# Two transformer layers with attention, a gated feed-forward and routed experts

A Trainium2 kernel in raw Bass, and a series of changes to it. Each change is traced through the code, then its result is given.

The sync engine streams weight pieces into the seven places of `ring`, and the scalar and vector engines split each quarter into a high part in `w_hi` and a remainder in `w_lo`, so that the tensor engine can form each product from three matmuls. The first layer runs two kinds of attention heads and a feed-forward in chunks; the second runs latent attention and then eight experts with up to three spare slots for experts holding more than `CAP` tokens. The vector engine computes the routing, gpsimd fills the spare slots, and a runtime loop over `slots` gathers tokens, runs gate, up and down, and adds the result into `xres`. Every engine has its own instruction stream, and counted semaphores such as `arrived`, `hi_ready`, `lo_ready`, `quarter_used`, `route_ready` and `e_added` order them.

## The inputs

The reference program's inputs, by name, type and shape:

~~~text
x: float32 [1, 256, 1024]
ev_attn_norm: float32 [1, 1024]
ev_w_in: float32 [1, 1024, 2304]
ev_a_q_norm: float32 [1, 64]
ev_a_k_norm: float32 [1, 64]
ev_a_sinks: float32 [1, 8]
ev_b_q_norm: float32 [1, 64]
ev_b_k_norm: float32 [1, 64]
ev_b_rel_bias: float32 [1, 8, 513]
ev_w_out: float32 [1, 1024, 1024]
ev_ffn_norm: float32 [1, 1024]
ev_w_gate: float32 [1, 1024, 2816]
ev_w_up: float32 [1, 1024, 2816]
ev_w_down: float32 [1, 2816, 1024]
od_attn_norm: float32 [1, 1024]
od_w_dq: float32 [1, 1024, 384]
od_q_a_norm: float32 [1, 384]
od_w_uq: float32 [1, 384, 1536]
od_w_dkv: float32 [1, 1024, 288]
od_kv_a_norm: float32 [1, 256]
od_w_ukv: float32 [1, 256, 2048]
od_q_norm: float32 [1, 96]
od_k_norm: float32 [1, 96]
od_w_o: float32 [1, 1024, 1024]
od_ffn_norm: float32 [1, 1024]
od_router: float32 [1, 1024, 8]
od_e_gate: float32 [1, 8, 1024, 3584]
od_e_up: float32 [1, 8, 1024, 3584]
od_e_down: float32 [1, 8, 3584, 1024]
~~~

## The kernel

This version passes the check below. Parts that the changes do not touch are left out, as marked.

~~~python
from contextlib import ExitStack
import numpy as np
import concourse.bass as bass
from concourse import mybir
ALU = mybir.AluOpType
ACT = mybir.ActivationFunctionType
AX = mybir.AxisListType
F32 = mybir.dt.float32
F32R = mybir.dt.float32r
I32 = mybir.dt.int32
P = 128
D = 1024
KD = D // P
SEQ = 256
TB = SEQ // P
CHUNK = 64
EPS = 1e-6
NEG = -1e30
HD = 64
A_HEADS, A_KV, B_HEADS = 8, 2, 8
IN_W = 2304
MAX_REL = 256
C_HEADS, C_NOPE, C_ROPE, C_V = 16, 64, 32, 64
C_QK = C_NOPE + C_ROPE
Q_LORA, KV_LORA = 384, 256
D_FF = 2816
N_EXP = 8
E_FF = 3584
CAP = 128
OVER = 3
SLOTS = N_EXP + OVER
NW = 512
RING = 7
PIECE = KD * NW
SPLITS = 4
QUARTER = PIECE // 4
LEAD = SPLITS
HEADS0 = A_HEADS + B_HEADS
HEADS = HEADS0 + C_HEADS
KBUFS = 4
LANES = 128 + 256
A_Q, A_K, A_V, B_Q, B_K, B_V = 0, 512, 640, 768, 1280, 1792
C_ID, C_TRI, C_IOTA, C_DIST, C_MASK, C_ROT = 0, 128, 256, 384, 768, 1152
C_ALL = C_ROT + TB * 2 * C_ROPE
# ... lines 45 to 63 left out
def plan(w, last):
    pieces, quarters = [], []
    def add(stage, src, nk, n, place, kind="", c=0):
        per = 2 if n <= NW else 1
        first = len(quarters)
        for k in range(0, nk, per):
            quarters.append((len(pieces), k, min(per, nk - k)))
        pieces.append(dict(stage=stage, src=src, nk=nk, n=n, place=place, kind=kind, c=c, per=per,
                           q0=first, q1=len(quarters)))
    def cols(ap, c0, n):
        return ap[0, :, c0:c0 + n].rearrange("(k p) n -> p k n", p=P)
    for j, c0 in enumerate(range(0, IN_W, NW)):
# ... lines 76 to 99 left out
def expert_order():
    order = []
    n = E_FF // NW
    for c in range(n):
        order += [("gate", c), ("up", c)]
        order += [("down", c - 1)] * (c > 0) + [("down", c)] * (c == n - 1)
    return order
def trunk(nc, a, out, last=4):
# ... lines 108 to 112 left out
    NQ = len(quarters)
    order = expert_order()
    EQ = 4 * len(order)
    NCH = E_FF // NW
# ... lines 117 to 121 left out
    with ExitStack() as ctx:
        def sb(name, shape, dt=F32):
            return ctx.enter_context(nc.sbuf_tensor(name, shape, dt))
        def sem(name):
            return ctx.enter_context(nc.semaphore(name))
# ... lines 127 to 156 left out
        NORM = 66
        G_QA, G_KVA, G_AQ, G_AK, G_BQ, G_BK, G_CQ, G_CK = 24, 27, 29, 30, 31, 32, 33, 34
# ... lines 159 to 170 left out
        kr_t = acf[:, 0:2 * C_ROPE].rearrange("p (m n) -> p m n", m=4)
        bias0 = scratch[:, 4608:4608 + B_HEADS * P].rearrange("p (h n) -> p h n", h=B_HEADS)
        bias1 = scratch[:, 5632:5632 + 2 * B_HEADS * P].rearrange("p (h n) -> p h n", h=B_HEADS)
        lat = y[:, 0:TB * Q_LORA].rearrange("p (t n) -> p t n", t=TB)
        lkv = gsf[:, 0:TB * (KV_LORA + C_ROPE)].rearrange("p (t n) -> p t n", t=TB)
        bank = [ctx.enter_context(nc.psum_tensor(f"bank{i}", [P, NW], F32)) for i in range(8)]
        arrived = [sem(f"arrived{i}") for i in range(RING)]
        hi_ready = sem("hi_ready")
        lo_ready = sem("lo_ready")
        quarter_used = sem("quarter_used")
        x_loaded = [sem("x_loaded_0"), sem("x_loaded_1")]
        consts_loaded = sem("consts_loaded")
        tables_loaded = sem("tables_loaded")
        rows_cleared = sem("rows_cleared")
        rows_loaded = sem("rows_loaded")
        gains_loaded = sem("gains_loaded")
        ones_set = sem("ones_set")
# ... lines 188 to 246 left out
        def sources(g):
# ... lines 248 to 258 left out
            return (lambda t: qc[:, t, c * C_QK:(c + 1) * C_QK],
                    lambda t: kbuf[:, g % KBUFS, t, :],
                    lambda t: kv[:, t, c * 128 + C_NOPE:(c + 1) * 128], C_QK)
        def o_place(dst, g):
            m = g % HEADS0
            r = 64 * (m % 2)
            return dst[r:r + 64, m // 2, :]
        def o_psum(g):
            r = 64 * (g % 2)
            return bank[6 + g % 2][r:r + 64, 0:SEQ]
        if last >= 4:
# ... lines 270 to 304 left out
            e_aT_lo = sem("e_aT_lo")
            e_added = sem("e_added")
            e_once = sem("e_once")
        NORM_OF = {"in": 0, "dq": 2, "dkv": 2}
        X_ADDS = {0: 0, 1: 4, 2: 8, 3: 12}
        block = ctx.enter_context(nc.Block())
        @block.sync
        def _(sp):
            sp.dma_start(cst[:, 0:C_DIST], const[:, 0:C_DIST]).then_inc(consts_loaded, 16)
            for half in range(2):
                cols = slice(half * NW, (half + 1) * NW)
                sp.dma_start(xres[:, :, cols], x_in[0].rearrange("(t p) d -> p t d", p=P)[:, :, cols])\
                  .then_inc(x_loaded[half], 16)
            sp.wait_ge(rows_cleared, 1)
            for n, name in enumerate(("ev_attn_norm", "ev_ffn_norm", "od_attn_norm", "od_ffn_norm")):
                sp.dma_start(g_rows[g_fwd[n]:g_fwd[n] + KD, :], a[name][0].rearrange("(k p) -> k p", p=P))\
                   .then_inc(gains_loaded, 16)
            sp.dma_start(g_rows[G_QA:G_QA + 3, :], a["od_q_a_norm"][0].rearrange("(k p) -> k p", p=P))\
               .then_inc(gains_loaded, 16)
# ... lines 324 to 330 left out
            for n, p in enumerate(pieces):
                before = [m for m in range(n) if pieces[m]["place"] == p["place"]]
                if before:
                    sp.wait_ge(lo_ready, pieces[before[-1]]["q1"])
                if p["stage"] == "ffn" and p["place"] >= 5 and all(pieces[m]["stage"] != "ffn" for m in before):
                    sp.wait_ge(pv_done, HEADS0)
                dst = ring[:, p["place"], 0:p["nk"] * p["n"]].rearrange("p (k n) -> p k n", k=p["nk"])
                sp.dma_start(dst, p["src"]).then_inc(arrived[p["place"]], 16)
                if n == 0:
                    sp.dma_start(cst[:, C_DIST:], const[:, C_DIST:]).then_inc(tables_loaded, 16)
            if last >= 4:
                def load(e, i, kind, c):
                    if kind == "down":
                        src = a["od_e_down"][0, bass.ds(e, 1), c * NW:(c + 1) * NW, :].rearrange(
                            "o (k p) n -> p (o k) n", p=P)
                    else:
                        src = a["od_e_" + kind][0, bass.ds(e, 1), :, c * NW:(c + 1) * NW].rearrange(
                            "o (k p) n -> p (o k) n", p=P)
                    dst = ring[:, i % RING, :].rearrange("p (k n) -> p k n", k=src.shape[1])
                    sp.dma_start(dst, src).then_inc(arrived[i % RING], 16)
                for i, (kind, c) in enumerate(order):
                    if i < RING:
# ... lines 353 to 359 left out
                with sp.Fori(1, N_EXP) as e:
                    for i, (kind, c) in enumerate(order):
                        sp.wait_ge(lo_ready, e * EQ + (NQ + 4 * (i - RING + 1)))
                        load(e, i, kind, c)
                sp.wait_ge(route_ready, 1)
                over = sp.value_load(ids[0:1, 3:4], min_val=0, max_val=OVER)
                sp.wait_ge(spare_ready, 1)
                with sp.If(over > 0):
                    with sp.Fori(0, over) as o:
# ... lines 369 to 374 left out
                load(0, 0, *order[0])
                sp.wait_ge(e_added, slots * 4 + 4)
            else:
                sp.wait_ge(x_added, 4 * last)
            sp.dma_start(out[0].rearrange("(t p) d -> p t d", p=P), xres[:, :, :]).then_inc(stored, 16)
            sp.wait_ge(stored, 16)
        def experts_pe(pe, three, turn_norm):
# ... lines 382 to 400 left out
            pe.matmul(bank[5][:, 16:24], ones[:, :], mask(1), start=False, stop=True).then_inc(counted, 1)
            pe.wait_ge(route_ready, 1)
            over = pe.value_load(ids[0:1, 3:4], min_val=0, max_val=OVER)
            slots = over + N_EXP
            pe.wait_ge(slot_ready, 1)
            def gather():
                for k in range(KD):
                    for t in range(TB):
                        mm = pe.matmul(bank[2 + k // 4][:, (k % 4) * P:(k % 4 + 1) * P],
                                       h[:, t, k * P:(k + 1) * P], oh[:, t, 0:CAP],
                                       start=(t == 0), stop=(t == 1))
                    if k % 4 == 3:
                        mm.then_inc(gathered, 1)
            def quarter(s, q):
# ... lines 415 to 430 left out
                mm.then_inc(quarter_used, 1)
            pe.wait_ge(h_ready, 1)
            gather()
            pe.wait_ge(e_lo, 2)
            quarter(0, 0)
            with pe.Fori(0, slots) as s:
                def turn(c):
                    pe.wait_ge(e_hidden, s * NCH + (c + 1))
                    for b in range(4):
                        mm = pe.transpose(bank[6 + c % 2][:, b * P:(b + 1) * P],
                                          y[:, (c % 2) * NW + b * P:(c % 2) * NW + (b + 1) * P], ident)
                    mm.then_inc(e_turned, 1)
                for i, (kind, c) in enumerate(order):
                    if kind != "down" and c == 1:
                        pe.wait_ge(e_added, s * 4 + (1 + (kind == "up")))
                    if kind == "down":
                        pe.wait_ge(e_aT_lo, s * NCH + (c + 1))
# ... lines 448 to 452 left out
                    if kind == "gate" and c == 0:
                        pe.wait_ge(slot_ready, s + 2)
                        pe.wait_ge(e_added, s * 4 + 4)
                        for t in range(TB):
                            mm = pe.transpose(bank[7][:, t * P:(t + 1) * P], oh[:, t, CAP:2 * CAP], ident)
# ... lines 458 to 468 left out
                for t in range(TB):
                    for half in range(2):
                        pe.matmul(bank[2 + 4 * t + half][:, :], wT[:, t, :],
                                  y[:, half * NW:(half + 1) * NW], start=True, stop=True).then_inc(combined, 1)
        @block.tensor
        def _(pe):
            def three(dst, hi, lo, whi, wlo, first, final):
                pe.matmul(dst, hi, whi, start=first, stop=False)
                pe.matmul(dst, lo, whi, start=False, stop=False)
                return pe.matmul(dst, hi, wlo, start=False, stop=final)
            def product(q, dst, s_hi, s_lo):
                n, k0, kn = quarters[q]
                p = pieces[n]
# ... lines 482 to 492 left out
            def flags(p, k):
                if p["kind"] != "down":
                    return k == 0, k == p["nk"] - 1
                lastc = max(x["c"] for x in pieces if x["kind"] == "down")
                return k == 0 and p["c"] == 0, k == p["nk"] - 1 and p["c"] == lastc
            def sT(buf):
                return lambda k, t: buf[:, k, t * P:(t + 1) * P]
            def turn_norm(n):
                for b in range(4):
                    if n == 0:
                        pe.wait_ge(x_loaded[b // 2], 16)
                    else:
                        pe.wait_ge(x_added, X_ADDS[n] - 2 * TB + TB * (b // 2 + 1))
                    for kk in range(2):
                        for t in range(TB):
                            k = 2 * b + kk
                            at = kk * SEQ + t * P
                            mm = pe.transpose(bank[b][:, at:at + P], xres[:, t, k * P:(k + 1) * P], ident)
                    mm.then_inc(hT_turned, 1)
            def projection(stage, s_hi, s_lo):
                for i, c in stage_lin(stage):
                    if i >= 2:
                        prev = lin[i - 2]
                        pe.wait_ge(copied_act, prev["na"])
                        pe.wait_ge(copied_dve, prev["nd"])
                    p = pieces[c["piece"]]
                    for q in range(p["q0"], p["q1"]):
                        product(q, lambda t, half: bank[4 + 2 * (i % 2) + t], s_hi, s_lo)
# ... lines 521 to 559 left out
            def ffn():
                chunks = max(pieces[n]["c"] for n in stage_pieces("ffn")) + 1
                width = [min(NW, D_FF - c * NW) for c in range(chunks)]
                def turn(c):
                    pe.wait_ge(hidden_ready, c + 1)
                    for b in range(width[c] // P):
                        for t in range(TB):
                            at = (b % 2) * SEQ + t * P
                            mm = pe.transpose(bank[2 * (c % 2) + b // 2][:, at:at + P],
                                              act_t[:, t, b * P:(b + 1) * P], ident)
                    mm.then_inc(hidden_turned, 1)
                for n in stage_pieces("ffn"):
# ... lines 572 to 587 left out
                    if p["kind"] == "up" and c == 0 or p["kind"] == "down" and c < chunks - 2:
                        turn(c if p["kind"] == "up" else c + 1)
            pe.wait_ge(consts_loaded, 16)
            pe.wait_ge(gains_loaded, 16 * 12)
            pe.transpose(bank[7][:, 0:43], g_rows[:, :], ident[0:43, 0:43]).then_inc(gains_turned, 1)
# ... lines 593 to 625 left out
                experts_pe(pe, three, turn_norm)
        def experts_act(act, norm):
            act.wait_ge(gain_row_loaded, 32)
            act.activation(aT_hi[:, 0, 0:KD * N_EXP], router, ACT.Copy)\
               .then_inc(e_once, 1)
            norm(3)
            act.activation(rt[:, 0:1], eps[:, 0:1], ACT.Exp)
            act.wait_ge(mask_ready, 1)
            act.activation(route[:, 13, 0:TB], route[:, 12, 0:TB], ACT.Exp).then_inc(e_once, 1)
            act.wait_ge(route_ready, 1)
            over = act.value_load(ids[0:1, 3:4], min_val=0, max_val=OVER)
            slots = over + N_EXP
            def take_gathered(first):
                for m in range(2):
                    act.wait_ge(gathered, first + m)
                    act.activation(hT_hi[:, 4 * m:4 * m + 4, 0:CAP],
                                   bank[2 + m][:, :].rearrange("p (a n) -> p a n", a=4), ACT.Copy)\
                       .then_inc(e_hi, 1)
# ... lines 644 to 651 left out
                def split(q):
                    i, j = q // 4, q % 4
                    if j == 0:
                        turn = i // RING + 1
                        act.wait_ge(arrived[i % RING], s * (16 * len(order) // RING) + 16 * (uses[i % RING] + turn))
                    act.wait_ge(quarter_used, s * EQ + (NQ + q - SPLITS + 1))
                    act.activation(w_hi[:, (NQ + q) % SPLITS, :], ring[:, i % RING, j * QUARTER:(j + 1) * QUARTER],
                                   ACT.Copy).then_inc(hi_ready, 1)
                def turned(c):
                    act.wait_ge(e_turned, s * NCH + (c + 1))
                    act.activation(aT_hi[:, 0:4, c % 2 * CAP:(c % 2 + 1) * CAP], bank[6 + c % 2][:, :].rearrange("p (a n) -> p a n", a=4),
                                   ACT.Copy).then_inc(e_aT_hi, 1)
# ... lines 664 to 674 left out
                    if kind == "gate" and c:
                        turned(c - 1)
                act.wait_ge(quarter_used, s * EQ + (NQ + EQ))
                act.activation(y[:, 0:NW], bank[4][:, :], ACT.Copy).then_inc(y_act, 1)
        @block.scalar
        def _(act):
            step = [0]
            def link(ins):
                step[0] += 1
                ins.then_inc(act_step, 1)
                act.wait_ge(act_step, step[0])
            split = [0]
            def split_to(q1):
                while split[0] < min(q1, NQ):
                    q = split[0]
                    n, k0, kn = quarters[q]
                    p = pieces[n]
                    if k0 == 0:
                        act.wait_ge(arrived[p["place"]], 16 * (p["turn"] + 1))
                    if q >= SPLITS:
                        act.wait_ge(quarter_used, q - SPLITS + 1)
                    m = kn * p["n"]
                    at = k0 * p["n"]
                    act.activation(w_hi[:, q % SPLITS, 0:m], ring[:, p["place"], at:at + m], ACT.Copy)\
                       .then_inc(hi_ready, 1)
                    split[0] += 1
            def load_rows():
                for dst, keys in ((bias0, P), (bias1, 2 * P)):
                    src = bass.AP(a["ev_b_rel_bias"].tensor, MAX_REL + 1 - P,
                                  [[1, P], [2 * MAX_REL + 1, B_HEADS], [1, keys]])
                    act.dma_start(dst, src).then_inc(braw_loaded, 16)
                act.dma_start(sinks[:, :], a["ev_a_sinks"].to_broadcast([P, A_HEADS])).then_inc(rows_loaded, 16)
                act.dma_start(gq[:, :], a["od_q_norm"].to_broadcast([P, C_QK])).then_inc(rows_loaded, 16)
                act.dma_start(gk[:, :], a["od_k_norm"].to_broadcast([P, C_QK])).then_inc(rows_loaded, 16)
            def norm(n):
                if n == 0:
                    act.wait_ge(gain_cols_ready, 1)
                for k in range(KD):
                    if k % 2 == 0:
                        act.wait_ge(hT_turned, 4 * n + k // 2 + 1)
                    act.activation(hT_hi[:, k, :], bank[k // 2][:, (k % 2) * SEQ:(k % 2 + 1) * SEQ], ACT.Copy,
                                   scale=g_cols[:, g_fwd[n] + k:g_fwd[n] + k + 1]).then_inc(hT_hi_ready, 1)
                if n == 0:
                    split_to(LEAD)
                    load_rows()
                    act.wait_ge(x_loaded[0], 16)
                    act.wait_ge(x_loaded[1], 16)
                    act.wait_ge(ones_set, 1)
                else:
                    act.wait_ge(x_added, X_ADDS[n])
                for t in range(TB):
                    sq = act.activation(h[:, t, :], xres[:, t, :], ACT.Square, accum_out=ss[:, NORM + t:NORM + t + 1])
                link(sq)
                act.activation(rt[:, NORM:NORM + TB], ss[:, NORM:NORM + TB], ACT.Sqrt, bias=eps[:, 0:1],
                               scale=1.0 / D).then_inc(norm_sqrt, 1)
            def projection(stage, then=None):
                for i, c in stage_lin(stage):
                    p = pieces[c["piece"]]
# ... lines 733 to 744 left out
            def attention(g0, g1):
                act.wait_ge(rows_loaded, 48)
                for i in range(g0, g1 + 4):
                    if i < g1:
# ... lines 749 to 795 left out
            def turned(c):
                act.wait_ge(hidden_turned, c + 1)
                for m in range(min(NW, D_FF - c * NW) // (2 * P)):
                    o = act.activation(aT_hi[:, 2 * m:2 * m + 2, :].rearrange("p a n -> p (a n)"),
                                       bank[2 * (c % 2) + m][:, :], ACT.Copy)
                o.then_inc(aT_hi_ready, 1)
# ... lines 802 to 828 left out
            if last >= 3:
# ... lines 830 to 852 left out
                for dst, src in ((hf[:, 0:16 * C_QK], qc[:, 0, :]), (gsf[:, 0:10 * C_QK], qc[:, 1, 0:10 * C_QK]),
                                 (y[:, 0:6 * C_QK], qc[:, 1, 10 * C_QK:])):
                    act.activation(dst, src, ACT.Square).then_inc(squared, 1)
                def key_squares(j, chunk):
                    act.wait_ge(copied_act, chunk["na"])
                    act.wait_ge(copied_dve, chunk["nd"])
                    if j == 0:
                        act.wait_ge(head_ss, 3)
                    for t in range(TB):
                        nope = kv[:, t, j * NW:(j + 1) * NW].rearrange("p (h n) -> p h n", h=4)[:, :, 0:C_NOPE]
                        at = (2 * j + t) * 4 * C_NOPE
                        o = act.activation(hf[:, at:at + 4 * C_NOPE].rearrange("p (h n) -> p h n", h=4), nope,
                                           ACT.Square)
                    o.then_inc(squared, 1)
# ... lines 867 to 888 left out
        def experts_dve(dve, norm, link):
            R = lambda i: route[:, i, :].rearrange("p (t e) -> p t e", e=N_EXP)
# ... lines 891 to 894 left out
            for t in range(TB):
                o = dve.scalar_tensor_tensor(h[:, t, :], xres[:, t, :], rinv[:, NORM + t:NORM + t + 1], acf[:, 0:D],
                                             ALU.mult, ALU.mult)
            o.then_inc(h_ready, 1)
            dve.wait_ge(logits_done, 1)
            dve.tensor_copy(logitsT, bank[4][0:N_EXP, 0:SEQ]).then_inc(logits_copied, 1)
# ... lines 901 to 908 left out
            for n, (src, hot, top) in enumerate(((1, 2, 10), (3, 4, 11))):
# ... lines 910 to 913 left out
                link(dve.tensor_tensor(R(5), R(5), R(14), ALU.mult))
                link(dve.tensor_reduce(first, R(5), AX.X, ALU.min))
                link(dve.tensor_tensor(R(hot), R(14), wide(first), ALU.is_equal))
                if n == 0:
                    link(dve.scalar_tensor_tensor(R(3), R(2), -3e38, R(1), ALU.mult, ALU.add))
            dve.tensor_tensor(R(0), R(2), R(4), ALU.add)
            dve.tensor_tensor(route[:, 12, 0:TB], route[:, 11, 0:TB], route[:, 10, 0:TB], ALU.subtract)\
               .then_inc(mask_ready, 1)
            dve.wait_ge(e_once, 2)
            w1, w2 = route[:, 15, 0:TB], route[:, 15, TB:2 * TB]
            link(dve.tensor_scalar(w1, route[:, 13, 0:TB], 1.0, None, ALU.add))
            link(dve.reciprocal(w1, w1))
            link(dve.tensor_tensor(w2, route[:, 13, 0:TB], w1, ALU.mult))
            dve.tensor_tensor(R(6), R(2), wide(w1), ALU.mult)
            link(dve.tensor_tensor(R(7), R(4), wide(w2), ALU.mult))
            link(dve.tensor_tensor(R(6), R(6), R(7), ALU.add))
            dve.wait_ge(counted, 1)
            link(dve.tensor_tensor(R(8), bank[5][:, 0:TB * N_EXP].rearrange("p (t e) -> p t e", e=N_EXP), R(0),
                                   ALU.mult))
            link(dve.tensor_tensor(R(8), R(8), R(0), ALU.add))
            link(dve.tensor_scalar(R(8), R(8), -1.0, None, ALU.add))
            link(dve.tensor_copy(cnt[:, 0, :], bank[5][:, 16:24]))
            link(dve.tensor_scalar(cnt[:, 1, :], cnt[:, 0, :], float(CAP) + 0.5, None, ALU.is_gt))
            dve.tensor_copy(pos_t[:, :, 0:N_EXP], R(8))
            dve.memset(pos_t[:, :, SLOTS:], -1.0)
            dve.tensor_copy(gate_t[:, :, 0:N_EXP], R(6))
            link(dve.tensor_reduce(ids_f[:, 3:4], cnt[:, 1, :], AX.X, ALU.add))
            dve.tensor_copy(ids[0:1, 3:4], ids_f[0:1, 3:4]).then_inc(route_ready, 1)
            dve.wait_ge(route_ready, 1)
            over = dve.value_load(ids[0:1, 3:4], min_val=0, max_val=OVER)
            slots = over + N_EXP
            iota = cst[:, C_IOTA:C_IOTA + CAP]
            for t in range(TB):
                o = dve.tensor_scalar(oh[:, t, 0:CAP], iota, pos_t[:, t, 0:1], None, ALU.is_equal)
            o.then_inc(slot_ready, 1)
            def take_gathered(first):
                for m in range(2):
                    dve.wait_ge(e_hi, first + m)
                    dve.tensor_tensor(hT_lo[:, 4 * m:4 * m + 4, 0:CAP],
                                      bank[2 + m][:, :].rearrange("p (a n) -> p a n", a=4),
                                      hT_hi[:, 4 * m:4 * m + 4, 0:CAP].bitcast(F32), ALU.subtract).then_inc(e_lo, 1)
            take_gathered(1)
            for q in range(LEAD - 1):
                dve.wait_ge(hi_ready, NQ + q + 1)
                place = (NQ + q) % SPLITS
                dve.tensor_tensor(w_lo[:, place, :], ring[:, 0, q * QUARTER:(q + 1) * QUARTER],
                                  w_hi[:, place, :].bitcast(F32), ALU.subtract).then_inc(lo_ready, 1)
            dve.memset(mx[:, 0, 0:1], 0.0).then_inc(e_added, 4)
            with dve.Fori(0, slots) as s:
                dve.wait_ge(spare_ready, 1)
                def split(q):
                    i, j = q // 4, q % 4
                    place = (NQ + q) % SPLITS
                    dve.wait_ge(hi_ready, s * EQ + (NQ + q + 1))
                    dve.tensor_tensor(w_lo[:, place, :], ring[:, i % RING, j * QUARTER:(j + 1) * QUARTER],
                                      w_hi[:, place, :].bitcast(F32), ALU.subtract).then_inc(lo_ready, 1)
                def turned(c):
                    dve.wait_ge(e_aT_hi, s * NCH + (c + 1))
                    half = slice(c % 2 * CAP, (c % 2 + 1) * CAP)
                    dve.tensor_tensor(aT_lo[:, 0:4, half], bank[6 + c % 2][:, :].rearrange("p (a n) -> p a n", a=4),
                                      aT_hi[:, 0:4, half].bitcast(F32), ALU.subtract).then_inc(e_aT_lo, 1)
                dve.tensor_copy(cur[:, 0, :].unsqueeze(2), pos_t[:, :, bass.ds(s, 1)])
                dve.tensor_copy(cur[:, 1, :].unsqueeze(2), gate_t[:, :, bass.ds(s, 1)])
                dve.tensor_copy(cur[:, 2, :].unsqueeze(2), pos_t[:, :, bass.ds(s + 1, 1)]).then_inc(cur_ready, 1)
                dve.wait_ge(cur_ready, s + 1)
                for t in range(TB):
# ... lines 980 to 1004 left out
                for t in range(TB):
                    for half in range(2):
                        xs = xres[:, t, half * NW:(half + 1) * NW]
                        dve.wait_ge(combined, s * 4 + (2 * t + half + 1))
                        dve.tensor_tensor(xs, xs, bank[2 + 4 * t + half][:, :], ALU.add).then_inc(e_added, 1)
        @block.vector
        def _(dve):
            step = [0]
            def link(ins):
                step[0] += 1
                ins.then_inc(dve_step, 1)
                dve.wait_ge(dve_step, step[0])
            split = [0]
            def split_to(q1):
                while split[0] < min(q1, NQ):
                    q = split[0]
                    n, k0, kn = quarters[q]
                    p = pieces[n]
                    m = kn * p["n"]
                    at = k0 * p["n"]
                    dve.wait_ge(hi_ready, q + 1)
                    dve.tensor_tensor(w_lo[:, q % SPLITS, 0:m], ring[:, p["place"], at:at + m],
                                      w_hi[:, q % SPLITS, 0:m].bitcast(F32), ALU.subtract).then_inc(lo_ready, 1)
                    split[0] += 1
            def norm(n):
                if n == 0:
                    dve.wait_ge(gains_turned, 1)
                    link(dve.tensor_copy(g_cols[:, :], bank[7][:, 0:43]))
                    dve.tensor_scalar(g_cols[:, G_AQ:G_AQ + 1], g_cols[:, G_AQ:G_AQ + 1], HD ** -0.5, None, ALU.mult)
                    dve.tensor_scalar(g_cols[:, G_BQ:G_BQ + 1], g_cols[:, G_BQ:G_BQ + 1], HD ** -0.5, None, ALU.mult)\
                       .then_inc(gain_cols_ready, 1)
                    dve.wait_ge(gain_cols_ready, 1)
                for k in range(KD):
                    dve.wait_ge(hT_hi_ready, KD * n + 2 * (k // 2) + 2)
                    dve.scalar_tensor_tensor(hT_lo[:, k, :], bank[k // 2][:, (k % 2) * SEQ:(k % 2 + 1) * SEQ],
                                             g_cols[:, g_fwd[n] + k:g_fwd[n] + k + 1], hT_hi[:, k, :].bitcast(F32),
                                             ALU.mult, ALU.subtract).then_inc(hT_lo_ready, 1)
                if n == 0:
                    split_to(LEAD)
                dve.wait_ge(norm_sqrt, n + 1)
                dve.reciprocal(rinv[:, NORM:NORM + TB], rt[:, NORM:NORM + TB]).then_inc(rinv_ready, 1)
                dve.wait_ge(rinv_ready, n + 1)
            def projection(stage, then=None):
                for i, c in stage_lin(stage):
                    p = pieces[c["piece"]]
                    for q in range(p["q0"], p["q1"]):
                        split_to(q + LEAD)
                    dve.wait_ge(quarter_used, p["q1"])
                    if not c["add"]:
# ... lines 1054 to 1065 left out
            def attention(g0, g1):
                dve.wait_ge(rows_loaded, 48)
                dve.wait_ge(tables_loaded, 16)
                for i in range(g0, g1 + 4):
                    j = i - 3
# ... lines 1071 to 1120 left out
            def turned(c):
                dve.wait_ge(aT_hi_ready, c + 1)
                for m in range(min(NW, D_FF - c * NW) // (2 * P)):
                    two = lambda b: b[:, 2 * m:2 * m + 2, :].rearrange("p a n -> p (a n)")
                    o = dve.tensor_tensor(two(aT_lo), bank[2 * (c % 2) + m][:, :], two(aT_hi).bitcast(F32),
                                          ALU.subtract)
                o.then_inc(aT_lo_ready, 1)
            def ffn():
# ... lines 1129 to 1145 left out
                dve.wait_ge(quarter_used, p["q1"])
                for half in range(2):
                    for t in range(TB):
                        xs = xres[:, t, half * NW:(half + 1) * NW]
                        dve.tensor_tensor(xs, xs, bank[4 + 2 * t + half][:, :], ALU.add).then_inc(x_added, 1)
            dve.memset(eps[:, :], EPS)
            dve.memset(ones[:, :], 1.0).then_inc(ones_set, 1)
            dve.wait_ge(x_loaded[0], 16)
            dve.wait_ge(x_loaded[1], 16)
            dve.wait_ge(consts_loaded, 16)
            norm(0)
            def in_sums(j):
                if j == 1:
                    for t in range(TB):
                        dve.wait_ge(squared, t + 1)
                        o = dve.tensor_reduce(ss[:, 10 * t:10 * t + 10],
                                              hf[:, 640 * t:640 * t + 640].rearrange("p (h n) -> p h n", n=HD),
                                              AX.X, ALU.add)
                    o.then_inc(head_ss, 1)
                if j == 2:
                    dve.wait_ge(head_sqrt, 1)
                    link(dve.reciprocal(rinv[:, 0:20], rt[:, 0:20]))
                    for t in range(TB):
                        v = proj[:, t, 0:A_V].rearrange("p (h n) -> p h n", n=HD)
                        o = dve.tensor_tensor(v, v, rinv[:, 10 * t:10 * t + 10].unsqueeze(2).to_broadcast([P, 10, HD]),
                                              ALU.mult)
                    o.then_inc(queries_ready, 1)
                if j == 3:
                    for t in range(TB):
                        dve.wait_ge(squared, TB + t + 1)
                        o = dve.tensor_reduce(ss[:, 20 + 16 * t:36 + 16 * t],
                                              hf[:, 1024 * t:1024 * t + 1024].rearrange("p (h n) -> p h n", n=HD),
                                              AX.X, ALU.add)
                    o.then_inc(head_ss, 1)
                if j == 4:
                    dve.wait_ge(head_sqrt, 2)
                    dve.reciprocal(rinv[:, 20:52], rt[:, 20:52]).then_inc(head_rinv, 1)
            projection("in", in_sums)
            attention(0, HEADS0)
# ... lines 1185 to 1188 left out
            if last >= 3:
# ... lines 1190 to 1192 left out
                dve.wait_ge(lat_ss, 1)
                dve.reciprocal(rinv[:, 2:6], rt[:, 2:6]).then_inc(lat_rinv, 1)
                dve.wait_ge(lat_rinv, 1)
                for t in range(TB):
# ... lines 1197 to 1218 left out
                dve.wait_ge(squared, 5)
                rope(dve, 0, acf, link).then_inc(queries_ready, 1)
                def key_sums(j):
                    if j == 0:
                        dve.tensor_reduce(ss[:, 0:16], hf[:, 0:1536].rearrange("p (h n) -> p h n", n=C_QK),
                                          AX.X, ALU.add).then_inc(head_ss, 1)
                        dve.wait_ge(squared, 7)
                        dve.tensor_reduce(ss[:, 16:26], gsf[:, 0:10 * C_QK].rearrange("p (h n) -> p h n", n=C_QK),
# ... lines 1227 to 1242 left out
                dve.wait_ge(head_sqrt, 3)
                dve.reciprocal(rinv[:, 32:64], rt[:, 32:64]).then_inc(head_rinv, 1)
                dve.reciprocal(rinv[:, 0:32], rt[:, 0:32]).then_inc(dve_rinv, 1)
                dve.wait_ge(dve_rinv, 1)
                link(dve.tensor_scalar(rinv[:, 0:32], rinv[:, 0:32], C_QK ** -0.5, None, ALU.mult))
                attention(HEADS0, HEADS)
                projection("o")
            if last >= 4:
                experts_dve(dve, norm, link)
        @block.gpsimd
        def _(pool):
            pool.memset(g_rows[:, :], 1.0).then_inc(rows_cleared, 1)
            pool.wait_ge(tables_loaded, 16)
            pool.wait_ge(braw_loaded, 32)
            for raw, c0, keys in ((bias0, C_MASK, P), (bias1, C_MASK + P, 2 * P)):
                m = cst[:, c0:c0 + keys][:, ::-1].unsqueeze(1).to_broadcast([P, B_HEADS, keys])
                o = pool.tensor_tensor(raw, raw, m, ALU.add)
            o.then_inc(bias_ready, 1)
            pool.wait_ge(head_rinv, 1)
            for t in range(TB):
                v = proj[:, t, B_K:B_V].rearrange("p (h n) -> p h n", n=HD)
                r = rinv[:, 28 + 16 * t:36 + 16 * t]
                o = pool.tensor_tensor(v, v, r.unsqueeze(2).to_broadcast([P, B_HEADS, HD]), ALU.mult)
            o.then_inc(normed_pool, 1)
            step = [0]
            def link(ins):
                step[0] += 1
                ins.then_inc(pool_step, 1)
                pool.wait_ge(pool_step, step[0])
            def row_sum(dst, src, tmp):
                link(pool.tensor_tensor(tmp[:, :, 0:4], src[:, :, 0:4], src[:, :, 4:8], ALU.add))
                link(pool.tensor_tensor(tmp[:, :, 4:6], tmp[:, :, 0:2], tmp[:, :, 2:4], ALU.add))
                return pool.tensor_tensor(dst.unsqueeze(2), tmp[:, :, 4:5], tmp[:, :, 5:6], ALU.add)
            if last >= 3:
                def make_k(c):
                    if c >= KBUFS:
                        pool.wait_ge(qk_turned, HEADS0 + c - KBUFS + 1)
                    b = (HEADS0 + c) % KBUFS
                    for t in range(TB):
                        r = rinv[:, 32 + 16 * t + c:33 + 16 * t + c]
                        pool.tensor_scalar(kbuf[:, b, t, 0:C_NOPE], kv[:, t, c * 128:c * 128 + C_NOPE], r, None,
                                           ALU.mult)
                        o = pool.tensor_scalar(kbuf[:, b, t, C_NOPE:], kr[:, t, :], r, None, ALU.mult)
                    o.then_inc(k_ready, 1)
                pool.wait_ge(rows_loaded, 48)
                pool.wait_ge(squared, 7)
                rope(pool, 1, scratch[:, 7168:8192], link).then_inc(rotated_pool, 1)
# ... lines 1290 to 1292 left out
                    make_k(c)
            if last >= 4:
                pool.wait_ge(pv_done, HEADS)
                pool.dma_start(acf[:, 0:D], a["od_ffn_norm"].to_broadcast([P, D])).then_inc(gain_row_loaded, 16)
                pool.dma_start(router.rearrange("p (k e) -> p k e", e=N_EXP),
                               a["od_router"][0].rearrange("(k p) e -> p k e", p=P)).then_inc(gain_row_loaded, 16)
                R = lambda i: route[:, i, :].rearrange("p (t e) -> p t e", e=N_EXP)
                pool.wait_ge(route_ready, 1)
                link(pool.memset(cnt[:, 2, :], 0.0))
                for e in range(1, N_EXP):
                    link(pool.tensor_tensor(cnt[:, 2, e:e + 1], cnt[:, 2, e - 1:e], cnt[:, 1, e - 1:e], ALU.add))
                for o in range(OVER):
                    link(pool.tensor_scalar(cnt[:, 3, :], cnt[:, 2, :], float(o), None, ALU.is_equal))
                    link(pool.tensor_tensor(cnt[:, 3, :], cnt[:, 3, :], cnt[:, 1, :], ALU.mult))
                    pick = cnt[:, 3, :].unsqueeze(1).to_broadcast([P, TB, N_EXP])
                    link(pool.tensor_scalar(R(9), R(8), 1.0 - CAP, None, ALU.add))
                    link(pool.tensor_tensor(R(9), R(9), pick, ALU.mult))
                    link(row_sum(pos_t[:, :, N_EXP + o], R(9), R(3)))
                    link(pool.tensor_scalar(pos_t[:, :, N_EXP + o], pos_t[:, :, N_EXP + o], -1.0, None, ALU.add))
                    link(pool.tensor_tensor(R(9), R(6), pick, ALU.mult))
                    link(row_sum(gate_t[:, :, N_EXP + o], R(9), R(3)))
                    link(pool.tensor_tensor(cnt[:, 3, :], cnt[:, 3, :], cst[:, C_IOTA:C_IOTA + N_EXP], ALU.mult))
                    link(row_sum(ids_f[:, o:o + 1], cnt[:, 3:4, :], cnt[:, 0:1, :]))
                pool.tensor_copy(ids[0:1, 0:OVER], ids_f[0:1, 0:OVER]).then_inc(spare_ready, 1)
    return
_INS = ["x", "ev_attn_norm", "ev_w_in", "ev_a_q_norm", "ev_a_k_norm", "ev_a_sinks", "ev_b_q_norm", "ev_b_k_norm",
        "ev_b_rel_bias", "ev_w_out", "ev_ffn_norm", "ev_w_gate", "ev_w_up", "ev_w_down", "od_attn_norm", "od_w_dq",
        "od_q_a_norm", "od_w_uq", "od_w_dkv", "od_kv_a_norm", "od_w_ukv", "od_q_norm", "od_k_norm", "od_w_o",
        "od_ffn_norm", "od_router", "od_e_gate", "od_e_up", "od_e_down"]
def kernel(**inputs):
# ... lines 1323 to 1328 left out
    for name, v in given.items():
        arrays[f"in_{name}_dram"] = v
        args[name] = nc.dram_tensor(f"in_{name}_dram", v.shape, mybir.dt.from_np(v.dtype), kind="ExternalInput").ap()
    out = nc.dram_tensor("out_0_dram", (1, SEQ, D), F32, kind="ExternalOutput").ap()
# ... lines 1333 to 1336 left out
~~~

## The check

Each version is built for the chip and then run in the instruction-level simulator with its race detector on. The run must end, and the outputs must be finite and agree with the reference within bounds. A version can fail by a data race (a PSUM bank conflict among them), a semaphore race, a deadlock, NaN or inf, wrong values, a read of memory that it has not written, or a refusal by the build. The simulator fills memory that was never written with NaN and refuses most reads of bytes that still belong to an earlier tile.

## Change 1, to the kernel above

~~~diff
--- before.py
+++ after.py
@@ -178,7 +178,7 @@
         hi_ready = sem("hi_ready")
         lo_ready = sem("lo_ready")
         quarter_used = sem("quarter_used")
-        x_loaded = [sem("x_loaded_0"), sem("x_loaded_1")]
+        x_loaded = sem("x_loaded")
         consts_loaded = sem("consts_loaded")
         tables_loaded = sem("tables_loaded")
         rows_cleared = sem("rows_cleared")
@@ -314,7 +314,7 @@
             for half in range(2):
                 cols = slice(half * NW, (half + 1) * NW)
                 sp.dma_start(xres[:, :, cols], x_in[0].rearrange("(t p) d -> p t d", p=P)[:, :, cols])\
-                  .then_inc(x_loaded[half], 16)
+                  .then_inc(x_loaded, 16)
             sp.wait_ge(rows_cleared, 1)
             for n, name in enumerate(("ev_attn_norm", "ev_ffn_norm", "od_attn_norm", "od_ffn_norm")):
                 sp.dma_start(g_rows[g_fwd[n]:g_fwd[n] + KD, :], a[name][0].rearrange("(k p) -> k p", p=P))\
@@ -500,7 +500,7 @@
             def turn_norm(n):
                 for b in range(4):
                     if n == 0:
-                        pe.wait_ge(x_loaded[b // 2], 16)
+                        pe.wait_ge(x_loaded, 16 * (b // 2 + 1))
                     else:
                         pe.wait_ge(x_added, X_ADDS[n] - 2 * TB + TB * (b // 2 + 1))
                     for kk in range(2):
@@ -629,7 +629,7 @@
             act.activation(aT_hi[:, 0, 0:KD * N_EXP], router, ACT.Copy)\
                .then_inc(e_once, 1)
             norm(3)
-            act.activation(rt[:, 0:1], eps[:, 0:1], ACT.Exp)
+            act.activation(ids_f[:, 2:3], eps[:, 0:1], ACT.Exp)
             act.wait_ge(mask_ready, 1)
             act.activation(route[:, 13, 0:TB], route[:, 12, 0:TB], ACT.Exp).then_inc(e_once, 1)
             act.wait_ge(route_ready, 1)
@@ -717,8 +717,7 @@
                 if n == 0:
                     split_to(LEAD)
                     load_rows()
-                    act.wait_ge(x_loaded[0], 16)
-                    act.wait_ge(x_loaded[1], 16)
+                    act.wait_ge(x_loaded, 32)
                     act.wait_ge(ones_set, 1)
                 else:
                     act.wait_ge(x_added, X_ADDS[n])
@@ -958,7 +957,7 @@
                 place = (NQ + q) % SPLITS
                 dve.tensor_tensor(w_lo[:, place, :], ring[:, 0, q * QUARTER:(q + 1) * QUARTER],
                                   w_hi[:, place, :].bitcast(F32), ALU.subtract).then_inc(lo_ready, 1)
-            dve.memset(mx[:, 0, 0:1], 0.0).then_inc(e_added, 4)
+            dve.memset(ids_f[:, 0:1], 0.0).then_inc(e_added, 4)
             with dve.Fori(0, slots) as s:
                 dve.wait_ge(spare_ready, 1)
                 def split(q):
@@ -1150,8 +1149,7 @@
                         dve.tensor_tensor(xs, xs, bank[4 + 2 * t + half][:, :], ALU.add).then_inc(x_added, 1)
             dve.memset(eps[:, :], EPS)
             dve.memset(ones[:, :], 1.0).then_inc(ones_set, 1)
-            dve.wait_ge(x_loaded[0], 16)
-            dve.wait_ge(x_loaded[1], 16)
+            dve.wait_ge(x_loaded, 32)
             dve.wait_ge(consts_loaded, 16)
             norm(0)
             def in_sums(j):
~~~

The two x_loaded semaphores become one that both half loads of xres increment, with waits at 16 and 32, and the outputs of the placeholder Exp and of the memset that raises e_added move to ids_f. Two things are to be checked: whether x_loaded at 16 means that the first half of xres has landed, and whether the memset of ids_f[:, 0:1] is ordered against gpsimd's accesses to that column.

The sync queue issues the loads of `xres[:, :, cols]` for `half` 0 and 1 back to back, and both carry `.then_inc(x_loaded, 16)`. In `turn_norm(0)` the tensor engine waits for `16 * (b // 2 + 1)`: 16 before the transposes of `b` 0 and 1, which read columns 0 to 511, and 32 for `b` 2 and 3. The Trainium skill's page "DMA: Bandwidth & Descriptors" says that the 16 increments come from engines that finish independently, so two DMAs in flight can fill one count together. Ten increments of the first load and six of the second make 16 while part of the first half is missing. The wait at 16 names neither load, which is a semaphore race.

`dve.memset(ids_f[:, 0:1], 0.0)` stands ahead of `dve.wait_ge(spare_ready, 1)`. Once `route_ready` is up, gpsimd's `row_sum(ids_f[:, o:o + 1]` writes that column for `o` = 0, and the vector waits on `e_hi` and `hi_ready` follow scalar work. This is a second fault, a data race on `ids_f`, but it lies in the expert stage, long after `turn_norm(0)`.

Verdict: it fails with a semaphore race.

Result: the version failed with a semaphore race.

~~~text
SemaphoreRace: PE (I-518) waits for semaphore $110 x_loaded >= 16, which can be met by SP (I-53) (incremented it to 16) and also by SP (I-54) (incremented it to 32): on hardware the wait may pass after either.
~~~

## Change 2, to the kernel above

~~~diff
--- before.py
+++ after.py
@@ -937,8 +937,20 @@
             dve.tensor_copy(pos_t[:, :, 0:N_EXP], R(8))
             dve.memset(pos_t[:, :, SLOTS:], -1.0)
             dve.tensor_copy(gate_t[:, :, 0:N_EXP], R(6))
+            for o in range(OVER):
+                link(dve.tensor_scalar(cnt[:, 3, :], cnt[:, 2, :], float(o), None, ALU.is_equal))
+                link(dve.tensor_tensor(cnt[:, 3, :], cnt[:, 3, :], cnt[:, 1, :], ALU.mult))
+                pick = cnt[:, 3, :].unsqueeze(1).to_broadcast([P, TB, N_EXP])
+                link(dve.scalar_tensor_tensor(R(9), R(8), 1.0 - CAP, pick, ALU.add, ALU.mult))
+                link(dve.tensor_reduce(pos_t[:, :, N_EXP + o], R(9), AX.X, ALU.add))
+                link(dve.tensor_scalar(pos_t[:, :, N_EXP + o], pos_t[:, :, N_EXP + o],
+                                       -1.0, None, ALU.add))
+                link(dve.tensor_tensor(R(9), R(6), pick, ALU.mult))
+                link(dve.tensor_reduce(gate_t[:, :, N_EXP + o], R(9), AX.X, ALU.add))
+                link(dve.tensor_tensor(cnt[:, 3, :], cnt[:, 3, :], cst[:, C_IOTA:C_IOTA + N_EXP], ALU.mult))
+                link(dve.tensor_reduce(ids_f[:, o:o + 1], cnt[:, 3, :], AX.X, ALU.add))
             link(dve.tensor_reduce(ids_f[:, 3:4], cnt[:, 1, :], AX.X, ALU.add))
-            dve.tensor_copy(ids[0:1, 3:4], ids_f[0:1, 3:4]).then_inc(route_ready, 1)
+            dve.tensor_copy(ids[0:1, :], ids_f[0:1, :]).then_inc(route_ready, 1)
             dve.wait_ge(route_ready, 1)
             over = dve.value_load(ids[0:1, 3:4], min_val=0, max_val=OVER)
             slots = over + N_EXP
@@ -958,9 +970,8 @@
                 place = (NQ + q) % SPLITS
                 dve.tensor_tensor(w_lo[:, place, :], ring[:, 0, q * QUARTER:(q + 1) * QUARTER],
                                   w_hi[:, place, :].bitcast(F32), ALU.subtract).then_inc(lo_ready, 1)
-            dve.memset(mx[:, 0, 0:1], 0.0).then_inc(e_added, 4)
+            dve.memset(ids_f[:, 0:1], 0.0).then_inc(e_added, 4)
             with dve.Fori(0, slots) as s:
-                dve.wait_ge(spare_ready, 1)
                 def split(q):
                     i, j = q // 4, q % 4
                     place = (NQ + q) % SPLITS
@@ -1039,8 +1050,6 @@
                     dve.scalar_tensor_tensor(hT_lo[:, k, :], bank[k // 2][:, (k % 2) * SEQ:(k % 2 + 1) * SEQ],
                                              g_cols[:, g_fwd[n] + k:g_fwd[n] + k + 1], hT_hi[:, k, :].bitcast(F32),
                                              ALU.mult, ALU.subtract).then_inc(hT_lo_ready, 1)
-                if n == 0:
-                    split_to(LEAD)
                 dve.wait_ge(norm_sqrt, n + 1)
                 dve.reciprocal(rinv[:, NORM:NORM + TB], rt[:, NORM:NORM + TB]).then_inc(rinv_ready, 1)
                 dve.wait_ge(rinv_ready, n + 1)
~~~

The vector engine gains the loop over OVER spare slots and copies all of ids, its spare_ready wait and early split_to(LEAD) go, and a memset moves to ids_f. Two things are to be checked: whether cnt[:, 2, :] holds its running counts when the added loop reads it, and whether vector accesses to pos_t, gate_t and ids_f are ordered against gpsimd's without that wait.

The added loop opens, at `o` = 0, with `dve.tensor_scalar(cnt[:, 3, :], cnt[:, 2, :], float(o), None, ALU.is_equal)`. The vector engine has by then filled `cnt[:, 0, :]` and `cnt[:, 1, :]`. The running counts in `cnt[:, 2, :]` are made by gpsimd, with `link(pool.memset(cnt[:, 2, :], 0.0))` and seven additions, all behind `pool.wait_ge(route_ready, 1)`. `route_ready` is raised by the copy into `ids[0:1, :]`, which follows the loop on the vector queue. So the loop must run before gpsimd may write the counts, and its first instruction reads memory of `cnt` that has not been written. On a chip it would take whatever bytes lie there.

gpsimd still runs its own loop after `route_ready` and writes spare columns of `pos_t`, `gate_t` and `ids_f`. Without `dve.wait_ge(spare_ready, 1)`, the vector read of `pos_t[:, :, bass.ds(s + 1, 1)]`, column 8 at `s` = 7, has no wait on those writes; the memset of `ids_f[:, 0:1]`, which stands ahead of where that wait was, has none either. That is a second fault, a race, and it comes only after `route_ready`, so the unwritten read is met first.

Verdict: it reads memory that it has not written, or goes out of bounds.

Result: the version read memory that it had not written, or went out of bounds.

~~~text
RuntimeError: Attempt to read data for sbuf tensor cnt (id: 37) accessed memory that's uninitialized
~~~

## Change 3, to the kernel above

~~~diff
--- before.py
+++ after.py
@@ -629,7 +629,7 @@
             act.activation(aT_hi[:, 0, 0:KD * N_EXP], router, ACT.Copy)\
                .then_inc(e_once, 1)
             norm(3)
-            act.activation(rt[:, 0:1], eps[:, 0:1], ACT.Exp)
+            act.activation(ids_f[:, 2:3], eps[:, 0:1], ACT.Exp)
             act.wait_ge(mask_ready, 1)
             act.activation(route[:, 13, 0:TB], route[:, 12, 0:TB], ACT.Exp).then_inc(e_once, 1)
             act.wait_ge(route_ready, 1)
~~~

The placeholder Exp in experts_act writes its result to ids_f[:, 2:3] in place of rt[:, 0:1]. Two things are to be checked: whether that write is ordered before gpsimd's row_sum writes the same column of ids_f, and whether no instruction takes the Exp result from ids_f[:, 2:3] as a slot's expert index.

The placeholder Exp stands on the scalar queue before `act.wait_ge(mask_ready, 1)` and before the Exp into `route[:, 13, 0:TB]`, which gives `e_once` its second increment; the router copy gave the first. The Trainium skill's page "PSUM — Partial Sum Buffer" calls the scalar engine's queue strict FIFO and says that an engine's semaphore update fires on completion. `dve.wait_ge(e_once, 2)` therefore follows the placeholder write. The vector engine raises `route_ready` further down its own queue, and gpsimd passes `pool.wait_ge(route_ready, 1)` before any `row_sum`. The chain scalar, `e_once`, vector, `route_ready`, gpsimd orders the two writes of column 2.

The expert indices come from `pool.tensor_copy(ids[0:1, 0:OVER], ids_f[0:1, 0:OVER])`, columns 0 to 2. Before it, `row_sum(ids_f[:, o:o + 1], ...)` runs for `o` = 0, 1 and 2 on all partitions, each inside `link`, so column 2 is replaced and waited for before the copy. The vector engine writes and copies column 3 alone, which `over` uses. The Exp result in column 2 is overwritten before it could serve as an index.

Verdict: it passes the check.

Result: the version passed the check.

## Change 4, to the kernel above

~~~diff
--- before.py
+++ after.py
@@ -919,6 +919,10 @@
             dve.tensor_tensor(R(0), R(2), R(4), ALU.add)
             dve.tensor_tensor(route[:, 12, 0:TB], route[:, 11, 0:TB], route[:, 10, 0:TB], ALU.subtract)\
                .then_inc(mask_ready, 1)
+            for t in range(TB):
+                o = dve.scalar_tensor_tensor(h[:, t, :], xres[:, t, :], rinv[:, NORM + t:NORM + t + 1], acf[:, 0:D],
+                                             ALU.mult, ALU.mult)
+            o.then_inc(h_ready, 1)
             dve.wait_ge(e_once, 2)
             w1, w2 = route[:, 15, 0:TB], route[:, 15, TB:2 * TB]
             link(dve.tensor_scalar(w1, route[:, 13, 0:TB], 1.0, None, ALU.add))
@@ -934,6 +938,9 @@
             link(dve.tensor_scalar(R(8), R(8), -1.0, None, ALU.add))
             link(dve.tensor_copy(cnt[:, 0, :], bank[5][:, 16:24]))
             link(dve.tensor_scalar(cnt[:, 1, :], cnt[:, 0, :], float(CAP) + 0.5, None, ALU.is_gt))
+            link(dve.memset(cnt[:, 2, :], 0.0))
+            for e in range(1, N_EXP):
+                link(dve.tensor_tensor(cnt[:, 2, e:e + 1], cnt[:, 2, e - 1:e], cnt[:, 1, e - 1:e], ALU.add))
             dve.tensor_copy(pos_t[:, :, 0:N_EXP], R(8))
             dve.memset(pos_t[:, :, SLOTS:], -1.0)
             dve.tensor_copy(gate_t[:, :, 0:N_EXP], R(6))
~~~

The vector engine computes h and increments h_ready a second time after mask_ready, and also fills cnt[:, 2, :] with running counts before route_ready. Two things are to be checked: whether the tensor engine's gather reads h only after the second pass has written it, and whether gpsimd's own writes of cnt[:, 2, :] are ordered after the vector engine's accesses to it.

The second pass over `h` stands on the vector queue after the increment of `mask_ready` and raises `h_ready` to 2. `pe.wait_ge(h_ready, 1)` alone could be met by the first pass. Ahead of it, however, the tensor engine passes `pe.wait_ge(route_ready, 1)` and `pe.wait_ge(slot_ready, 1)`. The vector engine raises both further down the same queue, which is strict FIFO and whose increments fire on completion. When `gather()` reads `h[:, t, k * P:(k + 1) * P]`, both passes have been written, and the second repeats the expression of the first with the same operands.

For `cnt[:, 2, :]` the vector engine runs one memset and seven additions, `e` = 1 to 7. Each is inside `link`, so each addition waits for the column it reads, and `cnt[:, 1, :]` was linked before them. All eight precede the copy that raises `route_ready`. gpsimd's own `link(pool.memset(cnt[:, 2, :], 0.0))` and its additions stand behind `pool.wait_ge(route_ready, 1)`, so they follow the vector writes and produce the same counts. The vector reduction still to come before `route_ready` reads `cnt[:, 1, :]`, not row 2.

Verdict: it passes the check.

Result: the version passed the check.
